# A change to a kernel

A Trainium2 kernel in raw Bass. Each change is traced through the code before it is run; then its result is given, and at the end why.

## The inputs

From the reference program:

~~~python
D_MODEL = 1024
BATCH = 1
SEQ = 256
DEPTH = 1
N_MEM = 256
EPS = 1e-6
NEG = -1e30
A_HEADS = 16
A_HEAD_DIM = 64
A_WIDTH = A_HEADS * A_HEAD_DIM
MOBA_BLOCK = 256
MOBA_TOPK = 3
MOBA_Q_CHUNK = 32
ROPE_THETA = 10000.0
B_HEADS = 8
B_KEY_DIM = 128
B_VAL_DIM = D_MODEL // B_HEADS
B_KEY_WIDTH = B_HEADS * B_KEY_DIM
B_VAL_WIDTH = B_HEADS * B_VAL_DIM
HGRN_CHUNK = 64
X_HEADS = 4
X_HEAD_DIM = D_MODEL // X_HEADS
FFN_HIDDEN = ((8 * D_MODEL + 3 * 256 - 1) // (3 * 256)) * 256
IN_WIDTHS = (A_WIDTH, A_WIDTH, A_WIDTH, B_KEY_WIDTH, B_KEY_WIDTH, B_VAL_WIDTH, B_VAL_WIDTH, D_MODEL, D_MODEL)
IN_WIDTH = A_WIDTH * 3 + B_KEY_WIDTH * 2 + B_VAL_WIDTH * 2 + D_MODEL * 2
DEPTH_2 = 2
CTX_LEN = 256
GRID_W = 64
N_MIXERS = 2
N_LAYERS_A = (DEPTH_2 + 1) // 2
N_LAYERS_B = DEPTH_2 // 2
BRANCH_WIDTH = D_MODEL
DA_HEAD_DIM = 64
DA_HEADS = BRANCH_WIDTH // (2 * DA_HEAD_DIM)
DA_QK_WIDTH = DA_HEADS * 2 * DA_HEAD_DIM
DA_IN_WIDTH = 2 * DA_QK_WIDTH + 2 * BRANCH_WIDTH
def setup_inputs(seed=0):
    out = dict(first_inputs(seed))
    for name, value in second_inputs(seed + 1).items():
        if name != "x":
            out[name + "_2"] = value
    return out
def setup_inputs(seed=0):
    import zlib
    import numpy as np
    out = dict(_drawn_inputs(seed))
    spreads = {}
    factors = {'norm_mix_g': 5.298,
     'hgrn_lb_logits': 2.695,
     'hgrn_norm_g': 7.691,
     'norm_x_g': 8.0,
     'norm_mem_g': 8.0,
     'norm_ffn_g': 3.948,
     'final_norm_g': 2.808,
     'ada_b_2': 2.678,
     'post_g_2': 2.721,
     'a_subln_g_2': 3.35,
     'b_qk_g_2': 8.0}
    for name, (base, spread) in spreads.items():
        noise = np.random.default_rng([zlib.crc32(name.encode()), seed]).standard_normal(out[name].shape)
        drawn = base * np.exp(spread * noise) if base else spread * noise
        out[name] = __import__('jax').numpy.asarray(drawn.astype(out[name].dtype))
    for name, factor in factors.items():
        out[name] = (out[name] * factor).astype(out[name].dtype)
    return out
~~~

## The kernel

This version passes the check below. Parts that the changes do not touch are left out, as marked.

~~~python
import math
from contextlib import ExitStack
import numpy as np
import concourse.bass as bass
from concourse import mybir
F32 = mybir.dt.float32
F32R = mybir.dt.float32r
I32 = mybir.dt.int32
U32 = mybir.dt.uint32
ALU = mybir.AluOpType
ACT = mybir.ActivationFunctionType
AX_X = mybir.AxisListType.X
P = 128
T = 256
D = 1024
DT = D // P
EPS = 1e-6
NEG = -1e30
FFN = 2816
FT = FFN // P
A_HEADS, A_HD = 16, 64
B_HEADS = 8
X_HEADS, X_HD = 4, 256
DA_HEADS, DA_HD = 8, 64
GQ_HEADS, GQ_KV, GQ_HD = 8, 2, 128
# ... lines 26 to 43 left out
def program(nc, dram, out_dram):
    ctx = ExitStack()
    with ctx:
# ... lines 47 to 60 left out
        def slab(name, i, shape, dt=F32, extra=0):
            return place(name, [P] + shape, dt, slab0 + i * SLAB + extra)
# ... lines 63 to 69 left out
        rt = ms
# ... lines 71 to 76 left out
        tab2 = place("tab2", [P, 4, T], F32, hmask_at)
        cs1 = place("cs1", [P, 2, T])
        cols = place("cols", [P, NCOLS])
        ada = place("ada", [P, 48, 2])
# ... lines 81 to 88 left out
        Q, K = slab("Q", 3, [DT, T]), slab("K", 4, [DT, T])
        V = slab("V", 5, [2, D])
        qb, fb, og = slab("qb", 6, [DT, T]), slab("fb", 7, [DT, T]), slab("og", 9, [DT, T])
# ... lines 92 to 98 left out
        qk = [slab("qk0", 5, [2, 4, T]), slab("qk1", 12, [2, 4, T])]
        KX, VX = slab("KX", 13, [DT, T]), slab("VX", 0, [2, D])
        HH, HLo = slab("HH", 7, [DT, T], F32R), slab("HLo", 8, [DT, T], F32R)
        GH, GL = slab("GH", 1, [DT, T], F32R), slab("GL", 2, [DT, T], F32R)
        hres = slab("hres", 3, [DT, T])
        NH, NL = slab("NH", 5, [DT, T], F32R), slab("NL", 6, [DT, T], F32R)
        QX = slab("QX", 7, [DT, T])
# ... lines 106 to 123 stand in the diff
        sc_bank = [psum("score0"), psum("score1")]
        pt_bank, o_bank, sum_bank = psum("pt_bank"), psum("o_bank"), psum("sum_bank")
        hg_banks = [(sc_bank[0], sc_bank[1]), (pt_bank, o_bank)]
        def sem(name):
            return ctx.enter_context(nc.semaphore(name))
# ... lines 129 to 148 left out
        hg_dec, hg_k = sem("hg_dec"), sem("hg_k")
        rot_ready, roped = sem("rot_ready"), sem("roped")
        scored, maxed, exped, probs_ready = (sem(n) for n in ("scored", "maxed", "exped", "probs_ready"))
        transposed, pt_ready, pv_done, heads_out = (sem(n) for n in ("transposed", "pt_ready", "pv_done", "heads_out"))
        gates_ready = sem("gates_ready")
        hg_qk, hg_scored, hg_taken, hg_att, hg_pv, hg_out = (sem(n) for n in
                                                             ("hg_qk", "hg_scored", "hg_taken", "hg_att", "hg_pv", "hg_out"))
        gate_used = sem("gate_used")
        dve_chain, act_chain = sem("dve_chain"), sem("act_chain")
# ... lines 158 to 163 left out
        steps = []
        tiles = []
        n_lin = [0]
        n_split = [0]
        n_ada = [0]
# ... lines 169 to 174 stand in the diff
                k = 0
                while k < kts and part != 1:
                    n = min(DT, kts - k)
                    tile = {"stage": stage, "t": tt, "k": k, "n": n, "kind": kind, "i": len(tiles)}
                    if kind == "split":
                        tile["s"] = n_split[0]
                        n_split[0] += 1
                    else:
                        tile["a"] = n_ada[0]
                        n_ada[0] += 1
                    tiles.append(tile)
                    pieces.append(tile)
                    k += n
            g = n_lin[0]
            n_lin[0] += 1
            stage_last[stage] = g
            slot = len(rot_uses)
            if evac[0] == "silu":
                rot_uses.append(("lin", g + 1))
                n_gate[0] += 1
            elif evac[0] == "zgate":
                n_z[0] += 1
                rot_uses.append(("z", n_z[0]))
            if part == 0:
                n_half[0] += 1
            pos = n_split[0]
            s = {"g": g, "pieces": pieces, "feat": feat, "op": op, "w": width, "evac": evac, "part": part,
                 "t": t, "stage": stage, "pos": pos, "kind": kind, "kts": kts, "half": n_half[0],
                 "slot": slot, "z": n_z[0], "gate": n_gate[0], "first_slot": None if feat or kind != "split" else (pos - 2) % HL}
            assert feat or (pos % 2 == 0)
# ... lines 205 to 211 stand in the diff
            n = n_norm[0]
            n_norm[0] += 1
            return {"n": n, "inv": 1.0 / n_in, "w": W}
        def new_sq(N, k, src, tts, K):
# ... lines 216 to 219 left out
        def sq_step(N, k, src, K=DT, after=None):
            s = new_sq(N, k, src, N["w"] // P, K)
            s["after"] = after
            s["pos"] = n_split[0]
            steps.append(("sq", s))
        def rt_step(N):
            steps.append(("rt", {"N": N, "n": N["n"], "tts": N["w"] // P}))
        def bc_step(N):
            N["r"] = n_bc[0]
            n_bc[0] += 1
            steps.append(("bc", {"N": N, "n": N["n"], "r": N["r"], "tts": N["w"] // P, "w": N["w"]}))
        def bc_with(N):
            lin_s = steps[-1][1]
            bc_step(N)
            lin_s["bc"] = steps.pop()[1]
        def gain_step(k, src, gain, H, L, after=None):
# ... lines 236 to 239 left out
        def shift_step(N, layer, st, src, H, L):
            first = n_op[0]
            n_op[0] += DT
            n_hi[0] += DT
            steps.append(("shift", {"N": N, "layer": layer, "st": st, "src": src, "H": H, "L": L, "op0": first,
                                    "hi0": n_hi[0] - DT, "u0": n_u[0], "pos": n_split[0]}))
            n_u[0] += DT
        def post_step(N, layer, st, y, res, k):
            n_res[0] += 1
            steps.append(("post", {"N": N, "layer": layer, "st": st, "y": y, "res": res, "k": k, "res_n": n_res[0]}))
            return n_res[0]
        lin_sq = [None]
        n_norm, n_sq, n_bc, n_op, n_hi, n_u, n_res, n_gate, n_half = ([0] for _ in range(9))
        units = []
        combos = []
        groups = []
        n_rope = [0]
        def rope_step(dst, halves, cos, sin, after_g=None, after_res=None):
            steps.append(("rope", {"r": n_rope[0], "dst": dst, "half": halves, "cos": cos, "sin": sin,
                                   "after_g": after_g, "after_res": after_res, "slot": len(rot_uses)}))
            n_rope[0] += 1
            rot_uses.append(("rope", n_rope[0]))
        def ada_some(k):
            for _ in range(k):
                if n_ada[0] < 48:
                    lin_step("ada", n_ada[0], DT, True, None, 2, "ada", "ada")
        def attention(new_units, fill):
            todo = []
            for cb in new_units:
                cb["c"] = len(combos)
                combos.append(cb)
                for u in cb["units"]:
                    u["u"] = len(units)
                    u["c"] = cb["c"]
                    units.append(u)
                cb["pvo"], cb["g0"] = len(pvs), len(groups)
                if cb["pv"]:
                    cb["o"] = len(pvs)
                    pvs.append(cb)
                    if cb["last"]:
                        cb["grp"] = len(groups)
                        groups.append(cb)
                todo.append(cb)
            for u in todo[0]["units"]:
                steps.append(("score_mm", u))
                steps.append(("score_exp", u))
            prev = None
            for j, cb in enumerate(todo):
                steps.append(("pscale", cb))
                nxt = todo[j + 1]["units"] if j + 1 < len(todo) else []
                for u in nxt:
                    steps.append(("score_mm", u))
                if prev is not None and prev["pv"]:
                    steps.append(("values", prev))
                fill()
                steps.append(("transp", cb))
                for u in nxt:
                    steps.append(("score_exp", u))
                if prev is not None and prev["pv"]:
                    steps.append(("values_out", prev))
                prev = cb
            steps.append(("values", prev))
            steps.append(("values_out", prev))
        pvs = []
        NX = new_norm(D, T)
        ops = []
# ... lines 306 to 311 left out
        def feat8(stage, op, evac, width=T, kts=DT, fill=None):
            for t in range(8):
                lin_step(stage, t, kts, True, op, width, evac)
                if fill:
                    fill(t)
# ... lines 317 to 339 left out
        def head_a(h):
# ... lines 341 to 346 left out
            vh = [V[:, i, h * 64:h * 64 + 64] for i in range(2)]
# ... lines 348 to 362 left out
        attention([head_a(h) for h in range(A_HEADS)], fill_w)
# ... lines 364 to 375 left out
        ops = []
        for k in range(DT):
            gain_step(k, memT[:, k, :], "norm_mem", MH[:, k, :], ML[:, k, :])
            ops.append(n_op[0])
        MW = operand(MH, ML, ops=ops)
        kv = [("k_x", t, ("R", KX, NM), True) for t in range(8)] + [("v_x", t, ("tok", VX, t, NM), False) for t in range(0, 8, 2)]
# ... lines 382 to 409 stand in the diff
            n_op[0] += 1
# ... lines 411 to 435 stand in the diff
            for dv in range(2):
                for kt in range(2):
                    pv.append((dv * 256, 256, VX[:, kt, h * 256 + dv * 128:h * 256 + dv * 128 + 128],
                               (kt * 256, 256), kt == 0, kt == 1))
            return {"units": [u], "blocks": [(0, 0), (128, 256), (256, 128), (384, 384)], "out": (0, 128), "pv": pv,
# ... lines 441 to 470 stand in the diff
            lin_step("q_2", t, DT, True, W2, 2 * T, ("act", Q2))
            if t:
                rope_step(Q2[:, t - 1, 0:T], 32, tab2[:, 0, :], tab2[:, 1, :], n_lin[0] - 2)
        for t in range(8):
            lin_step("k_2", t, DT, True, W2, 2 * T, ("act", K2))
            rope_step(K2[:, t - 1, 0:T] if t else Q2[:, 7, 0:T], 32, tab2[:, 0, :], tab2[:, 1, :], n_lin[0] - 2)
# ... lines 477 to 482 left out
        def head_da(h):
            made = []
            vh = [V2[:, i, h * 128:h * 128 + 128] for i in range(4)]
            for part in range(3):
                us = []
                for s in range(2):
                    qq = Q2[64 * s:64 * s + 64, h, :]
                    kk_ = K2[64 * s:64 * s + 64, h, :]
                    if part < 2:
                        segs = [(0, 512, None)]
                        mm = [(0, 512, qq[:, part * 128:part * 128 + 128], kk_, True, True)]
                    else:
                        segs = [(0, 256, None), (256, 256, None)]
                        mm = [(i * 256, 256, qq[:, 256 + i * 128:384 + i * 128], kk_[:, 256:512], True, True)
                              for i in range(2)]
                    us.append({"segs": segs, "scale": DA_HD ** -0.5, "rt": None, "mm": mm, "need_g": stage_last["v_2"],
# ... lines 499 to 581 stand in the diff
            made = []
            for part in range(2):
                u = {"segs": [(0, 512, None)], "scale": GQ_HD ** -0.5, "need_g": stage_last["v_3"], "need_rope": roped_3,
                     "rt": rt[:, q_norms[h]["n"], part:part + 1],
# ... lines 586 to 595 stand in the diff
        heads_3 = len(groups)
        feat8("z_3", W3x, ("zgate", QB, BH, BL))
        NZ = new_norm(D, T)
        for t in range(8):
            lin_step("w_out1", t, DT, True, operand(BH, BL), T, ("act", YB))
            sq_step(NZ, t, YB[:, t, :], DT, ("g", n_lin[0] - 1))
        rt_step(NZ)
        bc_step(NZ)
        for k in range(DT):
            last_res = post_step(NZ, 1, 0, YB[:, k, :], X2, k)
        splits = [t for t in tiles if t["kind"] == "split"]
# ... lines 607 to 612 stand in the diff
                s["i"] = s["N"]["rti"] = seen_rt
                seen_rt += 1
            seen_bc += kind == "bc" or "bc" in s
            seen_c += kind == "transp"
            s["combos"] = seen_c
# ... lines 618 to 624 stand in the diff
                uses = len(range(b, g + 1, NLIN))
                if uses:
                    eng.wait_ge(lin_out[b], uses)
        def lin_done(eng, s):
            if s["kind"] == "ada":
                eng.wait_ge(ada_used, s["pieces"][0]["a"] + 1)
            elif s["part"] == 0:
                eng.wait_ge(half_done, s["half"])
            else:
                eng.wait_ge(w_used, s["pos"])
        def source_ready(eng, after, first):
            if after is None:
                eng.wait_ge(x_in, 16)
            elif after == "mem":
# ... lines 639 to 646 stand in the diff
                eng.wait_ge(res_ready, after[1])
            elif after[0] == "heads":
                eng.wait_ge(heads_out, after[1])
        def half_views(i):
            grp, r = divmod(i, ROUNDS)
# ... lines 652 to 658 left out
        def landed(eng, tile):
            eng.wait_ge(w_landed[tile["i"] % RAW], 16 * (tile["i"] // RAW + 1))
        def rot_free(eng, slot):
            if slot >= 2:
                kind, n = rot_uses[slot - 2]
                if kind == "rope":
                    eng.wait_ge(roped, n)
                elif kind == "z":
                    eng.wait_ge(gate_used, n)
                else:
                    eng.wait_ge(lin_out[n % NLIN], n // NLIN + 1)
        block = ctx.enter_context(nc.Block())
        @block.sync
        def _(sp):
            sp.dma_start(cols[:, :], dram["cols"]).then_inc(cols_in, 16)
            sp.dma_start(xT[:, :, :], dram["xT"]).then_inc(x_in, 16)
            for name, dst in (("positions", rot[:, 0, 0:T].bitcast(I32)), ("ident", ident[:, :]),
                              ("ones", ones[:, :]), ("causal", causal[:, :]), ("hmask", hmask[:, :, :])):
                sp.dma_start(dst, dram[name]).then_inc(const_in, 16)
# ... lines 678 to 687 left out
                sp.dma_start(raw[:, i % RAW, 0:n], dram[tile["stage"]][tile["t"], :, tile["k"] * P:tile["k"] * P + n])\
# ... lines 689 to 692 left out
            sp.dma_start(out_dram, X2[:, :, :]).then_inc(stored, 16)
            sp.wait_ge(stored, 16)
        @block.tensor
        def _(pe):
# ... lines 697 to 706 left out
            def products(s):
# ... lines 708 to 720 left out
                if s["stage"] in ("br_attn", "wo_x"):
                    pe.wait_ge(heads_out, s["groups"])
# ... lines 723 to 729 left out
                H, L, wide = op["H"], op["L"], op["wide"]
# ... lines 731 to 740 left out
                for tile in s["pieces"]:
# ... lines 742 to 746 left out
                    for k in range(tile["n"]):
# ... lines 748 to 751 left out
                        if new:
                            pe.wait_ge(op_ready, op["ops"][kk])
# ... lines 754 to 774 left out
            def sq(s):
# ... lines 776 to 796 left out
            def score(u):
                i = u["u"]
                if i >= 2:
                    pe.wait_ge(exped, i - 1)
                if i == A_HEADS:
# ... lines 802 to 808 stand in the diff
            def transp(cb):
                c = cb["c"]
                pe.wait_ge(probs_ready, c + 1)
                if c:
                    pe.wait_ge(pt_ready, c)
                src = probs[:, cb["units"][-1]["u"] % 4, :]
# ... lines 815 to 817 left out
            def values(cb):
                pe.wait_ge(pt_ready, cb["c"] + 1)
                if cb["first"] and cb["g0"]:
                    pe.wait_ge(heads_out, cb["g0"])
# ... lines 822 to 826 left out
            def hform(s):
                i, r = s["i"], s["r"]
                pe.wait_ge(hg_qk, i + 1)
# ... lines 830 to 833 left out
                else:
                    pe.wait_ge(heads_out, att_a_groups)
                if s["grp"] == 1 and r == 1:
                    pe.wait_ge(hg_out, 2)
                banks = hg_banks[i % 2]
                for h in range(4):
                    hh = 4 * s["grp"] + h
                    qv = qk[i % 2][:, 0, h, :]
                    kv_ = kh[:, hh, :] if r < 2 else qk[i % 2][:, 1, h, :]
# ... lines 843 to 851 left out
            def hvalues(s):
                grp = s["grp"]
                after_lin(pe, stage_last["g_b"])
                pe.wait_ge(hg_taken, (grp + 1) * (LEVELS + 2))
# ... lines 856 to 872 left out
        def _(pool):
            nc.gpsimd.memset(mhalf[:, :], -0.5).then_inc(pool_const, 1)
            pool.wait_ge(pool_const, 1)
            for kind, s in steps:
# ... lines 877 to 885 left out
                if kind == "load_again":
                    pool.wait_ge(hg_out, 4)
                    pool.dma_start(hres[:, :, :], dram["xT"]).then_inc(x_again, 16)
                    pool.dma_start(tab2[:, :, :], dram["tab2"]).then_inc(tab_in, 16)
                if kind == "load_ctx":
                    pool.wait_ge(w_used, w_out_pos)
                    pool.dma_start(XC[:, :, :], dram["ctxT"]).then_inc(ctx_in, 16)
                if kind == "hform" and s["r"] >= 2:
                    i, r = s["i"], s["r"]
                    pool.wait_ge(hg_dec, s["grp"] * LEVELS + r - 1)
                    pool.wait_ge(hg_scored, i - 1)
                    half, _f, Bv, _q, kv_, _qd, kd = half_views(i)
                    w = 2 * half if i < 4 else half
                    nc.gpsimd.tensor_tensor(kd[:, :, 0:w], kv_[:, :, 0:w], Bv[:, :, 0:w], ALU.mult).then_inc(hg_k, 1)
        @block.scalar
        def _(act):
# ... lines 902 to 908 left out
            def split(upto, stream):
# ... lines 910 to 929 left out
            def square(s, src, W):
# ... lines 931 to 933 left out
                dst = sqr[:, m % 2, 0:W]
                if len(src.shape) == 3:
                    dst = dst.rearrange("p (h t) -> p h t", h=src.shape[1])
                scal.activation(dst, src, ACT.Square).then_inc(sq_ready, 1)
            def sq(s):
                source_ready(act, s["after"], s["k"] == 0)
                square(s, s["src"], s["N"]["w"])
            def linear(s):
# ... lines 942 to 947 left out
                elif ev[0] == "tok":
# ... lines 949 to 953 left out
                    else:
                        n = ev[3]["n"]
                        act.wait_ge(rt_ready, ev[3]["rti"] + 1)
                        for tt in range(2):
                            ins = scal.activation(ev[1][:, tt, cs], bank[:, tt * 2 * P:(tt + 1) * 2 * P], ACT.Copy,
                                                  scale=rt[:, n, tt:tt + 1])
# ... lines 960 to 968 left out
                elif ev[0] == "qk3":
                    lin_done(act, s)
                    square(s["sq"], bank[:, 0:W], W)
                    scal.activation(ev[1][:, t, 0:W], bank[:, 0:W], ACT.Copy, scale=col(*ev[2])).then_inc(free, 1)
# ... lines 973 to 978 left out
            def gain(s):
# ... lines 980 to 983 left out
                scal.activation(s["H"], s["src"], ACT.Copy, scale=col(s["gain"], s["k"])).then_inc(op_hi, 1)
            def shift(s):
                if s["pos"]:
                    act.wait_ge(w_used, s["pos"])
                for k in range(DT):
                    act.wait_ge(u_ready, s["u0"] + k + 1)
                    scal.activation(s["H"][:, s["st"], k, :], probs[:, k % 2, 0:T], ACT.Identity,
                                    bias=ada[:, 24 * s["layer"] + k, s["st"]:s["st"] + 1]).then_inc(op_hi, 1)
            def rope(s):
# ... lines 993 to 1002 left out
            def score(u):
# ... lines 1004 to 1007 left out
                for j, (c0, w, mask) in enumerate(u["segs"]):
                    dst = probs[:, i % 4, c0:c0 + w]
                    ins = scal.activation(dst, dst if mask is not None else sc_bank[i % 2][:, c0:c0 + w], ACT.Exp,
                                          bias=stat[:, 0, i % 4, j:j + 1],
                                          scale=u["scale"] if u["rt"] is None else stat[:, 3, i % 4, 0:1],
                                          accum_out=stat[:, 1, i % 4, j:j + 1])
                ins.then_inc(exped, 1)
            def transp(cb):
# ... lines 1016 to 1018 left out
                for src, dst, cs in cb["copies"]:
                    src = pt_bank[:, src]
                    if cs is not None:
                        dst = dst[:, cb["c"] % 2, cs]
                    else:
                        src = src.rearrange("p (a n) -> p a n", a=dst.shape[1])
                    scal.copy(dst, src).then_inc(pt_ready, 1)
            def hvalues(s):
                for j in range(2):
                    act.wait_ge(hg_pv, 2 * s["grp"] + j + 1)
                    a = 4 * s["grp"] + 2 * j
                    scal.copy(qb[:, a:a + 2, :], sc_bank[j][:, :].rearrange("p (h t) -> p h t", h=2))\
                        .then_inc(hg_out, 1)
# ... lines 1032 to 1038 left out
                        pos += tile["kind"] == "split"
# ... lines 1040 to 1045 left out
        def _(dve):
# ... lines 1047 to 1053 left out
            def split(upto, stream):
# ... lines 1055 to 1066 left out
            def setup(s):
                dve.wait_ge(const_in, 80)
                vec.tensor_scalar(lamt[:, 5:6], col("subln"), 1.0 - LAM_INIT, None, ALU.mult)
                chain(vec.tensor_copy(cs1[:, 0, :], rot[:, 0, 0:T].bitcast(I32)))
                chain(vec.tensor_scalar(rot[:, 1, 0:T], cs1[:, 0, :], col("invfreq"), None, ALU.mult))
                for j, shift in ((0, 0.25), (1, 0.0)):
                    ang, turns, dst = rot[:, 1, 0:T], rot[:, 1, T:2 * T], cs1[:, j, :]
# ... lines 1074 to 1080 left out
                    chain(vec.tensor_scalar(dst, dst, PI_F, -PI_F, ALU.min, ALU.max)) if j == 0 else \
                        vec.tensor_scalar(dst, dst, PI_F, -PI_F, ALU.min, ALU.max).then_inc(tables, 1)
# ... lines 1083 to 1096 left out
                vec.tensor_scalar(lamt[:, 4:5], lamt[:, 4:5], -LAM_INIT, None, ALU.add).then_inc(tables, 1)
            def two_parts(H, L, src):
                chain(vec.tensor_copy(H, src))
                return vec.tensor_sub(L, src, H.bitcast(F32))
            def r_of(N, w):
# ... lines 1102 to 1107 stand in the diff
                bank = lin[g % NLIN]
                free = lin_out[g % NLIN]
                if ev[0] in ("act", "tok", "qk3"):
                    return
                lin_done(dve, s)
                if ev == "ada":
                    vec.tensor_scalar(ada[:, t, :], bank[:, 0:2], col("ada_b", t), None, ALU.add).then_inc(free, 1)
                elif ev[0] == "R":
                    vec.tensor_mul(ev[1][:, t, :], bank[:, 0:W], r_of(ev[2], W)).then_inc(free, 1)
                elif ev[0] == "silu":
                    rot_free(dve, s["slot"])
                    vec.tensor_mul(rot[:, s["slot"] % 2, 0:W], bank[:, 0:W], r_of(ev[2], W)).then_inc(free, 1)
                elif ev[0] == "up":
# ... lines 1121 to 1124 left out
                    two_parts(FH[:, t, :], FL[:, t, :], r).then_inc(free, 1)
                elif ev[0] == "zgate":
                    O_, H, L = ev[1:]
# ... lines 1128 to 1130 left out
                    two_parts(H[:, t, :], L[:, t, :], r).then_inc(gate_used, 1)
# ... lines 1132 to 1146 left out
            def bc(s):
                N, w = s["N"], s["tts"]
                dve.wait_ge(rt_ready, N["rti"] + 1)
# ... lines 1150 to 1163 left out
            def gain(s):
                dve.wait_ge(op_hi, s["hi"])
                vec.scalar_tensor_tensor(s["L"], s["src"], col(s["gain"], s["k"]), s["H"].bitcast(F32), ALU.mult,
                                         ALU.subtract).then_inc(op_ready, 1)
            def shift(s):
                r = r_of(s["N"], T)
                j0, st = 24 * s["layer"], s["st"]
# ... lines 1171 to 1178 left out
                for k in range(DT + 1):
# ... lines 1180 to 1182 left out
                        vec.scalar_tensor_tensor(probs[:, k % 2, 0:T], s["src"][:, k, :], coef[:, 0, k:k + 1], r,
                                                 ALU.mult, ALU.mult).then_inc(u_ready, 1)
                    if k:
                        j = k - 1
                        dve.wait_ge(op_hi, s["hi0"] + k)
                        vec.scalar_tensor_tensor(s["L"][:, st, j, :], probs[:, j % 2, 0:T], ada[:, j0 + j, st:st + 1],
                                                 s["H"][:, st, j, :].bitcast(F32), ALU.add, ALU.subtract)\
# ... lines 1190 to 1196 stand in the diff
                    if s["res_n"] > 1:
                        dve.wait_ge(res_ready, s["res_n"] - 1)
                    dve.wait_ge(transposed, s["combos"])
                    chain(vec.tensor_mul(coef[:, 1, :], ada[:, j0 + 16:j0 + 24, st], colr(f"post{s['layer']}")))
                u = probs[:, 2 + k % 2, 0:T]
                chain(vec.scalar_tensor_tensor(u, s["y"], coef[:, 1, k:k + 1], r, ALU.mult, ALU.mult))
                vec.tensor_add(s["res"][:, k, :], s["res"][:, k, :], u).then_inc(res_ready, 1)
            def final(s):
# ... lines 1205 to 1207 left out
                vec.scalar_tensor_tensor(X2[:, k, :], hres[:, k, :], col("final", k), r_of(s["N"], T), ALU.mult,
                                         ALU.mult).then_inc(res_ready, 1)
            def headn(s):
                w = s["N"]["w"]
                r = r_of(s["N"], w)
                if s["gain"] is None:
# ... lines 1214 to 1220 stand in the diff
            def hgate(s):
                pr = s["pr"]
                r = r_of(s["N"], 512)
                dve.wait_ge(hg_out, 4)
                for j in range(2):
                    h = 2 * pr + j
# ... lines 1227 to 1231 left out
                two_parts(HH[:, two, :], HLo[:, two, :], qb[:, two, :]).then_inc(op_ready, 1)
            def rope(s):
# ... lines 1234 to 1237 left out
                vec.tensor_mul(s["dst"], s["dst"], s["cos"])
                chain(vec.tensor_mul(r, r, s["sin"]))
                vec.tensor_add(s["dst"], s["dst"], r).then_inc(roped, 1)
            def score(u):
# ... lines 1242 to 1245 left out
                for j, (c0, w, mask) in enumerate(u["segs"]):
                    src = sc_bank[i % 2][:, c0:c0 + w]
# ... lines 1248 to 1256 left out
                if u["rt"] is None:
                    vec.tensor_scalar(m, m, -u["scale"], None, ALU.mult).then_inc(maxed, 1)
                else:
                    dve.wait_ge(rt_ready, seen_rt_q)
                    vec.tensor_scalar(stat[:, 3, i % 4, 0:1], u["rt"], u["scale"], None, ALU.mult)
                    vec.tensor_scalar(m, m, -u["scale"], u["rt"], ALU.mult, ALU.mult).then_inc(maxed, 1)
# ... lines 1263 to 1283 left out
            def values(cb):
# ... lines 1285 to 1288 left out
                if ev[0] == "split":
# ... lines 1290 to 1294 left out
                    ins.then_inc(heads_out, 1)
                else:
                    vec.tensor_copy(ev[1], o_bank[:, 0:ev[2]]).then_inc(heads_out, 1)
            def hprep(s):
# ... lines 1299 to 1304 left out
            def hform(s):
                i, r, grp = s["i"], s["r"], s["grp"]
# ... lines 1307 to 1309 left out
                if i == 1:
                    after_lin(dve, g_br_attn)
                sc = P ** -0.5
                if r == 0:
# ... lines 1314 to 1319 stand in the diff
                half, Fv, Bv, qv, kv_, qd, _kd = half_views(i)
                lo = 0 if i < 4 or r == 1 else half
                vec.scalar_tensor_tensor(qd[:, :, lo:2 * half], qv[:, :, lo:2 * half], sc, Fv[:, :, lo:2 * half],
                                         ALU.mult, ALU.mult).then_inc(hg_qk, 1)
# ... lines 1324 to 1331 left out
                dve.wait_ge(hg_qk, i + 1)
                vec.tensor_mul(Fv[:, :, half:2 * half], Fv[:, :, half:2 * half], end1).then_inc(hg_dec, 1)
                dve.wait_ge(hg_dec, grp * LEVELS + r)
            def htake(s):
                i, r, grp = s["i"], s["r"], s["grp"]
# ... lines 1337 to 1351 left out
                                                  banks[j][:, :].rearrange("p (a n) -> p a n", n=P))
                    else:
                        ins = vec.tensor_copy(probs[:, 2, 2 * j * P:(2 * j + 2) * P].rearrange("p (a n) -> p a n", n=P),
                                              banks[j][:, :].rearrange("p (a n) -> p a n", n=2 * P)[:, :, 0:P])
# ... lines 1356 to 1362 stand in the diff
                    for tile in s["pieces"]:
                        split(pos + LOOK, tile["i"])
                        pos += tile["kind"] == "split"
                        stream = tile["i"] + 1
                else:
                    split(pos + LOOK, stream)
# ... lines 1369 to 1375 left out
def constants():
# ... lines 1377 to 1387 left out
    tok = np.arange(T)
# ... lines 1389 to 1431 left out
    arrays["ada"] = np.concatenate([tiled(a["ada_w_2"][i]) for i in range(2)])
# ... lines 1433 to 1440 left out
~~~

## The check

Each version is built for the chip and then run in the instruction-level simulator with its race detector on. The run must end, and the outputs must be finite and agree with the reference within bounds. A version can fail by a data race, a semaphore race, a deadlock, NaN or inf, wrong values, a read of memory that it has not written, or a refusal by the build. The simulator fills memory that was never written with NaN and refuses most reads of bytes that still belong to an earlier tile.

## Change 1, to the kernel above

~~~diff
--- before.py
+++ after.py
@@ -106,18 +106,18 @@
         CH, CL = slab("CH", 8, [DT, T], F32R), slab("CL", 9, [DT, T], F32R)
         FH, FL = slab("FH", 7, [FT, T], F32R), slab("FL", 10, [FT, T], F32R)
         X2, XC = slab("X2", 0, [DT, T]), slab("XC", 1, [DT, T])
-        WH, WL = slab("WH", 6, [2, DT, T], F32R), slab("WL", 8, [2, DT, T], F32R)
-        wideT = slab("wideT", 4, [2, 4, 512])
-        Q2, K2 = slab("Q2", 10, [DT, 2 * T]), slab("K2", 12, [DT, 2 * T])
-        V2 = slab("V2", 2, [4, D])
-        ZH, ZL = slab("ZH", 12, [DT, 2 * T], F32R), slab("ZL", 2, [DT, 2 * T], F32R)
-        Y2 = slab("Y2", 6, [DT, 2 * T])
+        WH, WL = slab("WH", 12, [2, DT, T], F32R), slab("WL", 3, [2, DT, T], F32R)
+        wideT = [slab("wideT0", 2, [4, 512]), slab("wideT1", 5, [4, 512])]
+        Q2, K2 = slab("Q2", 10, [DT, 2 * T]), slab("K2", 8, [DT, 2 * T])
+        V2 = slab("V2", 6, [4, D])
+        ZH, ZL = slab("ZH", 8, [DT, 2 * T], F32R), slab("ZL", 6, [DT, 2 * T], F32R)
+        Y2 = slab("Y2", 12, [DT, 2 * T])
         QB = slab("QB", 10, [DT, T])
         KB = slab("KB", 11, [GQ_KV, 2 * T])
         VB = slab("VB", 11, [4, GQ_KV * GQ_HD], F32, SLAB // 2)
-        BH, BL = slab("BH", 12, [DT, T], F32R), slab("BL", 13, [DT, T], F32R)
-        YB = slab("YB", 6, [DT, T])
-        W3H, W3L = slab("W3H", 2, [2, DT, T], F32R), slab("W3L", 8, [2, DT, T], F32R)
+        BH, BL = slab("BH", 8, [DT, T], F32R), slab("BL", 9, [DT, T], F32R)
+        YB = slab("YB", 12, [DT, T])
+        W3H, W3L = slab("W3H", 6, [2, DT, T], F32R), slab("W3L", 3, [2, DT, T], F32R)
         def psum(name):
             return ctx.enter_context(nc.psum_tensor(name, [P, 512], F32))
         lin = [psum(f"lin{i}") for i in range(NLIN)]
@@ -169,6 +169,12 @@
         n_z = [0]
         rot_uses = []
         stage_last = {}
+        lin_of = {}
+        pending = []
+        defer = [False]
+        def evac_pending():
+            while pending:
+                steps.append(("evac", pending.pop(0)))
         def lin_step(stage, t, kts, feat, op, width, evac, kind="split", part=None):
             pieces = []
             for tt in ([t] if feat else [t, t + 1]):
@@ -205,7 +211,11 @@
             if evac[0] == "qk3":
                 s["sq"] = new_sq(evac[3], 0, None, width // P, 1)
                 lin_sq[0] = s["sq"]
+            s["later"] = defer[0]
             steps.append(("lin", s))
+            lin_of[stage, t] = g
+            if defer[0]:
+                pending.append(s)
         def operand(H, L, wide=False, ops=None):
             return {"H": H, "L": L, "wide": wide, "ops": ops}
         def new_norm(n_in, W):
@@ -382,28 +392,37 @@
         ROUNDS = LEVELS + 2
         def hform(i):
             steps.append(("hform", {"grp": i // ROUNDS, "r": i % ROUNDS, "i": i}))
+        def hg_norm(pr):
+            N = new_norm(P, 512)
+            sq_step(N, 0, qb[:, 2 * pr:2 * pr + 2, :], 1, ("hg", 2 * (pr // 2) + 2))
+            hg_norms.append(N)
+            rt_step(N)
+        hg_norms = []
+        defer[0] = True
         hform(0)
         for i in range(2 * ROUNDS):
             if i + 1 < 2 * ROUNDS:
                 hform(i + 1)
+            steps.append(("htake", {"grp": i // ROUNDS, "r": i % ROUNDS, "i": i}))
+            evac_pending()
             if kv:
                 n, t, ev, feat = kv.pop(0)
                 lin_step(n, t, DT, feat, MW, T, ev)
                 if n == "k_x" and t == 0:
                     bc_with(NM)
+                ada_some(1)
             else:
                 ada_some(2)
-            steps.append(("htake", {"grp": i // ROUNDS, "r": i % ROUNDS, "i": i}))
             if i % ROUNDS == ROUNDS - 1:
                 steps.append(("hvalues", {"grp": i // ROUNDS}))
+            if i in (ROUNDS, ROUNDS + 1):
+                hg_norm(i - ROUNDS)
+        evac_pending()
+        defer[0] = False
         steps.append(("load_again", {}))
-        hg_norms = []
-        for pr in range(4):
-            N = new_norm(P, 512)
-            sq_step(N, 0, qb[:, 2 * pr:2 * pr + 2, :], 1, "hg")
-            hg_norms.append(N)
-            rt_step(N)
-            ada_some(1)
+        hg_norm(2)
+        hg_norm(3)
+        ada_some(6)
         ops = []
         for pr, N in enumerate(hg_norms):
             bc_step(N)
@@ -411,25 +430,31 @@
             steps.append(("hgate", {"N": N, "pr": pr}))
             ops += [n_op[0]] * 2
         feat8("br_hgrn", operand(HH, HLo, ops=ops), ("gate_b", None))
-        def residual(stage, op, kts, gain, H, L, W2=None):
+        def residual(stage, op, kts, gain, H, L, beside=None):
             N = new_norm(D, T)
             ops = []
             for t in range(8):
                 lin_step(stage, t, kts, True, op, T, ("add", hres))
-                sq_step(N, t, hres[:, t, :], DT, ("g", n_lin[0] - 1))
+                if t == 0 and beside:
+                    beside()
+                sq_step(N, t, hres[:, t, :], DT, ("g", lin_of[stage, t]))
                 if gain:
                     gain_step(t, hres[:, t, :], gain, H[:, t, :], L[:, t, :], ("g", n_lin[0] - 1))
                     ops.append(n_op[0])
             rt_step(N)
+            ada_some(3 if gain else 0)
             return N, operand(H, L, ops=ops) if gain else None
         N3, op3 = residual("w_out", operand(GH, GL), DT, "norm_x", NH, NL)
         steps.append(("load_ctx", {}))
-        for t in range(8):
-            lin_step("q_x", t, DT, True, op3, T, ("R", QX, N3))
-            if t == 0:
-                bc_with(N3)
+        q_todo = list(range(8))
+        def q_x():
+            lin_step("q_x", q_todo.pop(0), DT, True, op3, T, ("R", QX, N3))
+        q_x()
+        bc_with(N3)
+        for _ in range(3):
+            q_x()
         def head_x(h):
-            u = {"segs": [(0, 256, None), (256, 256, None)], "scale": X_HD ** -0.5, "rt": None, "need_g": stage_last["q_x"],
+            u = {"segs": [(0, 256, None), (256, 256, None)], "scale": X_HD ** -0.5, "rt": None, "need_q": 2 * h + 1,
                  "mm": [(s * 256, 256, QX[:, 2 * h + k, s * 128:s * 128 + 128], KX[:, 2 * h + k, :], k == 0, k == 1)
                         for s in range(2) for k in range(2)]}
             pv = []
@@ -441,30 +466,40 @@
                     "copies": [(slice(0, 512), probsT, slice(0, 512))], "first": True, "last": True,
                     "evac": ("split", [(CH[:, 2 * h + dv, :], CL[:, 2 * h + dv, :], slice(dv * 256, dv * 256 + 256))
                                        for dv in range(2)])}
-        attention([head_x(h) for h in range(X_HEADS)], lambda: ada_some(3))
+        def fill_x():
+            if q_todo:
+                q_x()
+                q_x()
+                ada_some(1)
+            else:
+                ada_some(5)
+        attention([head_x(h) for h in range(X_HEADS)], fill_x)
         N4, op4 = residual("wo_x", operand(CH, CL), DT, "norm_ffn", NH, NL)
         for t in range(FT):
             lin_step("gate", t, DT, True, op4, T, ("silu", None, N4))
             if t == 0:
                 bc_with(N4)
             lin_step("up", t, DT, True, op4, T, ("up", None, N4))
-        N5, _ = residual("ffn_out", operand(FH, FL), FT, None, None, None)
+        ada_some(48)
+        g_ada = stage_last["ada"]
+        NP = [new_norm(D, T), new_norm(D, T)]
+        for k in range(DT):
+            sq_step(NP[1], k, XC[:, k, :], DT, "ctx")
+        rt_step(NP[1])
+        ops_c = []
+        def ctx_norm():
+            bc_step(NP[1])
+            shift_step(NP[1], 0, 1, XC, WH, WL)
+            ops_c.extend(n_op[0] - DT + k + 1 for k in range(DT))
+        N5, _ = residual("ffn_out", operand(FH, FL), FT, None, None, None, ctx_norm)
         bc_step(N5)
-        NP = [new_norm(D, T), new_norm(D, T)]
         for k in range(DT):
             n_res[0] += 1
             steps.append(("final", {"N": N5, "k": k, "res_n": n_res[0]}))
             sq_step(NP[0], k, X2[:, k, :], DT, ("res", n_res[0]))
         rt_step(NP[0])
-        ada_some(48)
-        g_ada = stage_last["ada"]
-        for k in range(DT):
-            sq_step(NP[1], k, XC[:, k, :], DT, "ctx")
-        rt_step(NP[1])
-        ops = []
-        for st, src in ((0, X2), (1, XC)):
-            bc_step(NP[st])
-            shift_step(NP[st], 0, st, src, WH, WL)
+        bc_step(NP[0])
+        shift_step(NP[0], 0, 0, X2, WH, WL)
         ops2 = [n_op[0] - DT + k + 1 for k in range(DT)]
         W2 = operand(WH, WL, True, ops2)
         for t in range(8):
@@ -499,83 +534,103 @@
                                "need_rope": roped_2})
                 if part < 2:
                     blocks = [(kt * 128, kt * 128) for kt in range(4)]
-                    copies = [(slice(0, 512), wideT[:, h % 2, :, part * 128:part * 128 + 128], None)]
+                    copies = [(slice(0, 512), wideT[h % 2][:, :, part * 128:part * 128 + 128], None)]
                 else:
                     blocks = [(0, 0), (128, 256), (256, 128), (384, 384)]
-                    copies = [(slice(0, 512), wideT[:, h % 2, 2:4, 256:512], None)]
+                    copies = [(slice(0, 512), wideT[h % 2][:, 2:4, 256:512], None)]
                 pv = []
                 if part == 2:
                     for n, kt in enumerate((2, 3, 0, 1)):
                         w = 512 if kt >= 2 else 256
-                        pv.append((0, w, vh[kt], wideT[:, h % 2, kt, 0:w], n == 0, n == 3))
+                        pv.append((0, w, vh[kt], wideT[h % 2][:, kt, 0:w], n == 0, n == 3))
                 made.append({"units": us, "blocks": blocks, "out": (0, 128), "pv": pv, "copies": copies, "head": h,
                              "first": True, "last": True, "evac": ("copy", Q2[:, h, :], 512)})
             return made
-        attention([c for h in range(DA_HEADS) for c in head_da(h)], lambda: None)
-        heads_2 = len(groups)
+        heads_before = len(groups)
         sub = []
-        for h in range(DA_HEADS):
+        fills = [0]
+        def sub_norm(h):
             N = new_norm(P, 512)
             sub.append(N)
-            sq_step(N, 0, Q2[:, h, :], 1, ("heads", heads_2 - DA_HEADS + h + 1))
+            sq_step(N, 0, Q2[:, h, :], 1, ("heads", heads_before + h + 1))
             rt_step(N)
         def sub_apply(h):
             bc_step(sub[h])
             n_res[0] += 1
-            steps.append(("headn", {"N": sub[h], "dst": Q2[:, h, :], "gain": ("subln", 0), "res_n": n_res[0]}))
+            steps.append(("headn", {"N": sub[h], "dst": Q2[:, h, :], "gain": ("subln", 0), "res_n": n_res[0],
+                                    "heads": heads_before + h + 1}))
+        def fill_da():
+            h, part = divmod(fills[0], 3)
+            fills[0] += 1
+            if part == 1 and h >= 1:
+                sub_norm(h - 1)
+            if part == 2 and h >= 1:
+                sub_apply(h - 1)
+        attention([c for h in range(DA_HEADS) for c in head_da(h)], fill_da)
+        sub_norm(DA_HEADS - 1)
         for t in range(8):
-            sub_apply(t)
             lin_step("z_2", t, DT, True, W2, 2 * T, ("zgate", Q2, ZH, ZL))
-        feat8("w_out0", operand(ZH, ZL), ("act", Y2), 2 * T)
-        NY = [new_norm(D, T), new_norm(D, T)]
-        for st in range(2):
-            for k in range(DT):
-                sq_step(NY[st], k, Y2[:, k, st * T:(st + 1) * T], DT, ("g", n_lin[0] - 1))
-            rt_step(NY[st])
+            if t == 0:
+                sub_apply(DA_HEADS - 1)
+        NY = new_norm(D, 2 * T)
+        for t in range(8):
+            lin_step("w_out0", t, DT, True, operand(ZH, ZL), 2 * T, ("act", Y2))
+            sq_step(NY, t, Y2[:, t, :], DT, ("g", n_lin[0] - 1))
+        rt_step(NY)
         NQ = [new_norm(D, T), new_norm(D, T)]
         ops3 = []
-        for st in range(2):
+        def add_y(st, ks):
             res = XC if st else X2
-            bc_step(NY[st])
-            for k in range(DT):
-                r = post_step(NY[st], 0, st, Y2[:, k, st * T:(st + 1) * T], res, k)
+            for k in ks:
+                r = post_step(NY, 0, st, Y2[:, k, st * T:(st + 1) * T], res, k)
                 sq_step(NQ[st], k, res[:, k, :], DT, ("res", r))
-            rt_step(NQ[st])
+            if ks[-1] == DT - 1:
+                rt_step(NQ[st])
+        def norm_q(st):
             bc_step(NQ[st])
-            shift_step(NQ[st], 1, st, res, W3H, W3L)
+            shift_step(NQ[st], 1, st, XC if st else X2, W3H, W3L)
             ops3.append([n_op[0] - DT + k + 1 for k in range(DT)])
+        bc_step(NY)
+        add_y(0, range(DT))
+        norm_q(0)
         W3x = operand(W3H, W3L, False, ops3[0])
-        W3 = operand(W3H, W3L, True, ops3[1])
         q_norms = [new_norm(P, T) for _ in range(GQ_HEADS)]
         k_norms = [new_norm(P, 2 * T) for _ in range(GQ_KV)]
+        late = None
+        def finish(late):
+            if late is None:
+                return
+            steps.append(("sqmm", late["sq"]))
+            rt_step(late["N"])
+            if late["t"] is not None:
+                rope_step(QB[:, late["t"], :], 64, tab2[:, 2, :], tab2[:, 3, :], late["g"])
         def q_tile(t):
             lin_step("q_3", t, DT, True, W3x, T, ("qk3", QB, ("qk_g", 0), q_norms[t]))
-            return steps[-1][1]["sq"], q_norms[t], n_lin[0] - 1
+            finish(late)
+            return {"sq": lin_sq[0], "N": q_norms[t], "g": n_lin[0] - 1, "t": t}
+        for t in range(2):
+            late = q_tile(t)
+        finish(late)
         late = None
-        def finish(late):
-            steps.append(("sqmm", late[0]))
-            rt_step(late[1])
-            if late[2] is not None:
-                rope_step(QB[:, late[0]["t"], :], 64, tab2[:, 2, :], tab2[:, 3, :], late[2])
-        for t in range(GQ_HEADS):
-            now = q_tile(t)
-            now[0]["t"] = t
-            if late:
-                finish(late)
-            late = now
+        add_y(1, range(DT))
+        norm_q(1)
+        W3 = operand(W3H, W3L, True, ops3[1])
+        for t in range(2, 6):
+            late = q_tile(t)
         for t in range(GQ_KV):
             lin_step("k_3", t, DT, True, W3, 2 * T, ("qk3", KB, ("qk_g", 1), k_norms[t]))
             finish(late)
-            late = (lin_sq[0], k_norms[t], None)
-        for part in range(2):
-            lin_step("v_3", 0, DT, False, W3, 2 * T, ("tok", VB, 0, None), "split", part)
-            if part == 0:
-                finish(late)
+            late = {"sq": lin_sq[0], "N": k_norms[t], "t": None}
+        for t in range(6, 8):
+            late = q_tile(t)
+        finish(late)
         for t in range(GQ_KV):
             bc_step(k_norms[t])
             n_res[0] += 1
             steps.append(("headn", {"N": k_norms[t], "dst": KB[:, t, :], "gain": None, "res_n": n_res[0]}))
             rope_step(KB[:, t, 0:T], 64, tab2[:, 2, :], tab2[:, 3, :], None, n_res[0])
+        for part in range(2):
+            lin_step("v_3", 0, DT, False, W3, 2 * T, ("tok", VB, 0, None), "split", part)
         roped_3 = n_rope[0]
         def head_gq(h):
             kv_ = h // (GQ_HEADS // GQ_KV)
@@ -586,10 +641,10 @@
                      "mm": [(0, 512, QB[:, h, part * 128:part * 128 + 128], KB[:, kv_, :], True, True)]}
                 pv = []
                 if part == 1:
-                    pv = [(0, 256, VB[:, kt, kv_ * 128:kv_ * 128 + 128], wideT[:, h % 2, kt, 0:256], kt == 0, kt == 3)
+                    pv = [(0, 256, VB[:, kt, kv_ * 128:kv_ * 128 + 128], wideT[h % 2][:, kt, 0:256], kt == 0, kt == 3)
                           for kt in range(4)]
                 made.append({"units": [u], "blocks": [(kt * 128, kt * 128) for kt in range(4)], "out": (0, 128),
-                             "pv": pv, "copies": [(slice(0, 512), wideT[:, h % 2, :, part * 128:part * 128 + 128], None)],
+                             "pv": pv, "copies": [(slice(0, 512), wideT[h % 2][:, :, part * 128:part * 128 + 128], None)],
                              "head": h, "first": True, "last": True, "evac": ("copy", QB[:, h, :], T)})
             return made
         attention([c for h in range(GQ_HEADS) for c in head_gq(h)], lambda: None)
@@ -607,6 +662,8 @@
         assert n_norm[0] <= 40
         done_groups = seen_rt = seen_bc = seen_c = 0
         for kind, s in steps:
+            if kind == "evac":
+                continue
             if kind in ("sq", "sqmm", "bc") or "bc" in s:
                 (s["bc"] if "bc" in s else s).update(n_rt=seen_rt, n_bc=seen_bc)
             if kind == "rt":
@@ -618,7 +675,7 @@
             s["groups"] = done_groups
             if kind == "values_out" and s["last"]:
                 done_groups += 1
-        seen_rt_q = q_norms[-1]["rti"] + 1
+        seen_rt_q = max(n["rti"] for n in q_norms + k_norms) + 1
         w_out_pos = max(s["pos"] for k, s in steps if k == "lin" and s["stage"] == "w_out")
         def after_lin(eng, g):
             for b in range(NLIN):
@@ -639,8 +696,8 @@
                 eng.wait_ge(mem_in, 16)
             elif after == "ctx":
                 eng.wait_ge(ctx_in, 16)
-            elif after == "hg":
-                eng.wait_ge(hg_out, 4)
+            elif after[0] == "hg":
+                eng.wait_ge(hg_out, after[1])
             elif after[0] == "g":
                 after_lin(eng, after[1])
             elif after[0] == "res":
@@ -802,7 +859,7 @@
                     pe.wait_ge(hg_out, 4)
                 if "need_rope" in u:
                     pe.wait_ge(roped, u["need_rope"])
-                after_lin(pe, u["need_g"])
+                after_lin(pe, lin_of["q_x", u["need_q"]] if "need_q" in u else u["need_g"])
                 for c0, w, q_, k_, st, sp_ in u["mm"]:
                     last = nc.tensor.matmul(sc_bank[i % 2][:, c0:c0 + w], q_, k_, start=st, stop=sp_)
                 last.then_inc(scored, 1)
@@ -1102,6 +1159,9 @@
                 dve.wait_ge(rstd_ready, N["r"] + 1)
                 return rstd[:, N["r"] % 2, 0:w]
             def linear(s):
+                if not s["later"]:
+                    evacuate(s)
+            def evacuate(s):
                 if "bc" in s:
                     bc(s["bc"])
                 g, ev, t, W = s["g"], s["evac"], s["t"], s["w"]
@@ -1190,7 +1250,7 @@
                             .then_inc(op_ready, 1)
             def post(s):
                 k, st = s["k"], s["st"]
-                r = r_of(s["N"], T)
+                r = r_of(s["N"], s["N"]["w"])[:, st * T:(st + 1) * T]
                 if k == 0:
                     after_lin(dve, stage_last["w_out1" if s["layer"] else "w_out0"])
                     j0 = 24 * s["layer"]
@@ -1214,7 +1274,7 @@
                     after_lin(dve, stage_last["k_3"])
                     vec.tensor_mul(s["dst"], s["dst"], r).then_inc(res_ready, 1)
                 else:
-                    dve.wait_ge(heads_out, heads_2)
+                    dve.wait_ge(heads_out, s["heads"])
                     vec.scalar_tensor_tensor(s["dst"], s["dst"], lamt[:, 5:6], r, ALU.mult, ALU.mult)\
                         .then_inc(res_ready, 1)
                 dve.wait_ge(res_ready, s["res_n"])
@@ -1314,6 +1374,7 @@
                     vec.tensor_scalar(qk[i % 2][:, 0, :, :], qb[:, hs, :], sc, None, ALU.mult).then_inc(hg_qk, 1)
                     if i:
                         dve.wait_ge(hg_k, key_rounds(i))
+                        dve.wait_ge(hg_qk, i)
                     chain(vec.tensor_copy(decF[:, :, :], fb[:, hs, :]))
                     chain(vec.memset(decB[:, :, :], 1.0))
                     return
@@ -1356,7 +1417,7 @@
                 ins.then_inc(hg_taken, 1)
             do = {"setup": setup, "lin": linear, "rt": rt_, "bc": bc, "cosr": cosr, "gain": gain, "shift": shift,
                   "post": post, "final": final, "headn": headn, "hgate": hgate, "score_exp": score, "pscale": prob,
-                  "values_out": values, "rope": rope, "hprep": hprep, "hform": hform, "htake": htake}
+                  "values_out": values, "rope": rope, "hprep": hprep, "hform": hform, "htake": htake, "evac": evacuate}
             pos = stream = 0
             for kind, s in steps:
                 if kind == "lin":
~~~

### Trace

1. The hunks in order.
 - Slabs: WH to 12-13, WL to 3-4, wideT split over 2 and 5, K2 to 8-9, V2 to 6-7, ZH to 8-9, ZL to 6-7, Y2 to 12-13, BH/BL to 8/9, YB to 12, W3H to 6-7, W3L to 3-4.
 - `lin_step`: `lin_of`, `pending`, `defer`, "evac" steps on `lin` banks.
 - HGRN loop: `htake` earlier, one `ada` per kv step, `hg_norm(0/1)` inside; `("hg", n)` on `hg_out`.
 - `residual`: `beside`, extra `ada`.
 - `q_x`: four tiles before cross attention, four in its fills; `need_q`.
 - Context norm (`NP[1]`) beside `ffn_out`; `ops_c` is never read.
 - Sub-norms moved into the DA attention; NY becomes one 512-wide norm; `q_3`/`k_3`/`v_3` reordered; `post` slices r.
 - `hform` gets `dve.wait_ge(hg_qk, i)`; `headn` waits `s["heads"]`; `seen_rt_q` is a max.

2. Slab size is 8 x 256 x 4 = 8192 bytes. FH is 22 KiB, so slabs 7 to 9.75; FL is 10 to 12.75. Does WH at 12 hit FL while `ffn_out` runs? `ctx_norm` runs after `ffn_out` t=0 with st=1: `s["H"][:, 1]` is slab 13 and `L[:, 1]` is slab 4. FL stops inside 12 and hres is only 3. KX in 13 was last read by cross scores; ACT's `act.wait_ge(w_used, s["pos"])` covers `ffn_out` t=0, which the PE finishes after those scores. DVE writes L only after `op_hi`. The overlap is avoided by the st index.

3. Then st=0 writes WH slab 12 and WL slab 3. Its pos counts all of `ffn_out`, so FL is finished. Slab 3 is hres: `final` reads hres on DVE and increments `res_ready`; the squares of X2 wait for it, and `r_of(NP[0])` follows those squares. hres's own squares precede N5's rt. No reader remains.

4. The wide operand takes `ops2` from st=0, now traced last. `op_ready` is raised in DVE order, so those counts exceed every one of st=1's. `k_3` uses `ops3[1]` and `q_3` `ops3[0]`, each the last part its matmuls need.

5. DA layout: Q2 is 10-11, K2 8-9, V2 6-7, wideT 2 and 5, WH 12-13, WL 3-4, X2 0, XC 1: all disjoint. `z_2` then writes ZH over K2 and ZL over V2; DVE's `lin_done` waits `w_used` for z_2, and the Trainium skill's TensorE page says matmuls start and complete in program order, so earlier scores and values are done. Y2 over WH needs `w_out0`, which needs every ZH, hence all of z_2. W3H over ZL has `shift`'s pos wait past `w_out0`; W3L over WL is later than z_2. YB over Y2 comes after both `post` passes. GQ wideT (2, 5) misses W3L (3, 4).

6. Deferred evacuation. Five named PSUM banks besides `lin` leave NLIN at most 3; take 3. Iteration i issues lins 2i and 2i+1 and evacuates 2i-2 and 2i-1 before them. PE's lin 2i needs 2i-3 (evacuated at i-1), lin 2i+1 needs 2i-2 (evacuated at i, after `htake(i)`). `htake(i)` needs PE `hform(i)`, issued in iteration i-1. First trip: lins 0 and 1 have free banks. Middle, i=5: lin 11 needs lin 8, evacuated after `htake(5)`. Last: the final `evac_pending()` empties the list. No cycle over banks.

7. `v_x` has evac "tok": DVE's `evacuate` returns and ACT frees the bank at the lin step. Could an increment of `lin_out` be met out of turn by two engines? The PE does not refill a bank before its earlier use is freed, so increments stay ordered per bank.

8. `bc_with(NM)` follows its lin at once, so `steps[-1]` is the lin. DVE's part runs in the evac of iteration 1. Would the PE, waiting for it, block DVE? Before it DVE has `hform(2)`, which needs slot reuse after `hform(0)`, and `htake(1)`, which needs `hform(1)`; both PE forms precede the lin. What remains is the weight lookahead of `split(pos + LOOK, stream)`: a raw slot that needs `ada` 0 consumed would sit behind the PE's bc. The limits in `split`, LOOK, RAW and the place of PE's bc are left out, so no cycle is established.

9. The annotation loop skips "evac", so `combos`, `groups` and bc's `n_bc` are not overwritten. The dispatch of unknown kinds on PE and ACT is left out; "load_again" already passes through the same lists without an entry in DVE's `do`.

10. `hg_norm(0)` at i=ROUNDS reads qb heads 0-1 and waits `hg_out` 2*(0//2)+2 = 2, raised by group 0's `hvalues` at ROUNDS-1. pr=2 waits 4. DVE's rt needs PE's sq after lins already unblocked by iteration i's evac.

11. `hform` r=0 for group 1 overwrites decF/decB; `hg_qk` i is incremented by the previous `hform`, already issued on DVE, so the wait ends and orders its reads.

12. Cross attention: before it q_x 0-3. Score of head 1 at j=0 needs tile 3, head 2 at j=1 needs 5 (fill j=0), head 3 at j=2 needs 7 (fill j=1). `lin_of["q_x", need_q]` is resolved when the engine body runs, after all tiles exist. N3's rstd slot stays valid, as the next bc is N4's. NH is rewritten only from `wo_x`, after those matmuls.

13. DA fills: at j=3h+1, `sub_norm(h-1)`. Head h-1's `values_out` was traced at j=3h, giving `heads_out` heads_before+h, the count waited. At j=3h+2, `sub_apply(h-1)` multiplies Q2 after `r_of`, hence after ACT's square read. Head 7: sub_norm after attention, apply after z_2 t=0, whose zgate reads only head 0; zgate t=7 follows. `res_n` counts follow step order.

14. NY: w=512 with K=8. Does accumulating four columns break the written bits? The rule in the Trainium skill's PSUM page clears a whole bank on a start flag; the passing D norms already accumulate two token tiles over eight k, so a start per column would already lose sums. The matmul lines of `sq` are left out, and no printed limit is two. rstd: NY takes slot a, NQ[0] a+1, add_y(1) still reads a, NQ[1] takes a+2 only afterwards. The slice `[:, st*T:(st+1)*T]` matches.

15. `q_3` run: q0, q1 (finish 0), finish 1; then q2 (late None), q3..q5, k0 finishes q5, k1 finishes k0, q6 finishes k1, q7 finishes q6, finish q7. Ten sqmm, each once, at most one square ahead in `sqr`'s two halves. `roped_3` counts all ropes; `seen_rt_q` covers q7. Norm count is 33, under 40.

16. No printed line yields a fault. The riskiest new access is the context shift writing WH/WL beside `ffn_out`, closed by the st=1 slabs (13 and 4) and `act.wait_ge(w_used, s["pos"])`. Leftover risk is a cycle at the deferred bc of k_x. The forecast is that the version passes.

Verdict before the run: it passes the check (chance of passing: 66 in 100).

### Result

The version passed the check.

## Why change 1 passed

A near version failed with a data race:

~~~text
RaceCondition: Single-core race (core 0)
WRITE(decF_91) without proper synchronization with prior op READ(decF_91) which is DVE instruction #441, but this WRITE is only synchronized with DVE instructions through #438.
[cut]
~~~

From that version to this one:

~~~diff
--- before.py
+++ after.py
@@ -436,10 +436,10 @@
             for t in range(8):
                 lin_step(stage, t, kts, True, op, T, ("add", hres))
-                sq_step(N, t, hres[:, t, :], DT, ("g", n_lin[0] - 1))
+                if t == 0 and beside:
+                    beside()
+                sq_step(N, t, hres[:, t, :], DT, ("g", lin_of[stage, t]))
                 if gain:
                     gain_step(t, hres[:, t, :], gain, H[:, t, :], L[:, t, :], ("g", n_lin[0] - 1))
                     ops.append(n_op[0])
-                if t == 0 and beside:
-                    beside()
             rt_step(N)
             ada_some(3 if gain else 0)
@@ -553,5 +553,5 @@
             N = new_norm(P, 512)
             sub.append(N)
-            sq_step(N, 0, Q2[:, h, :], 1, ("heads", heads_before + 3 * h + 3))
+            sq_step(N, 0, Q2[:, h, :], 1, ("heads", heads_before + h + 1))
             rt_step(N)
         def sub_apply(h):
@@ -559,5 +559,5 @@
             n_res[0] += 1
             steps.append(("headn", {"N": sub[h], "dst": Q2[:, h, :], "gain": ("subln", 0), "res_n": n_res[0],
-                                    "heads": heads_before + 3 * h + 3}))
+                                    "heads": heads_before + h + 1}))
         def fill_da():
             h, part = divmod(fills[0], 3)
@@ -1375,4 +1375,5 @@
                     if i:
                         dve.wait_ge(hg_k, key_rounds(i))
+                        dve.wait_ge(hg_qk, i)
                     chain(vec.tensor_copy(decF[:, :, :], fb[:, hs, :]))
                     chain(vec.memset(decB[:, :, :], 1.0))
~~~

The most easily broken place is the reset of `decF` at group 1's r = 0 `hform` (i = ROUNDS). The round before reads `decF` through `Fv` in the `scalar_tensor_tensor` that ends `.then_inc(hg_qk, 1)`. Each `hform` raises `hg_qk` once, so `dve.wait_ge(hg_qk, i)` before `chain(vec.tensor_copy(decF...` covers all i earlier rounds.

Without that line, the near version's race detector reported a write of `decF_91` ordered only through DVE #438 against the read at #441. That read is likely the previous round's; the message gives no source line.

The kernel before the change lacked the wait too. There, each `lin` except the "tok" tiles of `v_x`, which ACT evacuates, was evacuated on DVE straight after `hform(i + 1)`. For a split tile, `lin_done` waits for `w_used` from a product that the PE issues after `pe.wait_ge(hg_qk, i + 1)`. That likely ordered the read indirectly. With `defer`, the evacuated `lin` comes from an earlier iteration, so this cover is gone.

The deciding rule comes from the message: DVE program order alone does not order this write after the read. The Trainium skill's VectorE page reports stale same-engine read-after-write without a semaphore, but gives no measurement for write-after-read. The near version's effect on a chip is not run.

The trace in hindsight. The forecast was right. Step 11 decided it: it cites `hg_qk` i and the reads of `decF`, the very pair that the near version left unordered. It does not say why the wait became necessary, namely that deferring took away the evacuation's indirect order. Step 16 named the context shift as riskiest; the near run shows a failure at `decF` instead.

Recounted: 22 KiB for FH, 33 norms (counting NM, whose `new_norm` call is left out), ten `sqmm`.

Step 6 guessed NLIN = 3. Steps 8, 9 and 14 rested on left-out lines: the weight lookahead, dispatch of "evac", and the matmuls of `sq`. The pass settles these doubts for this simulator run, including the possible cycle at the deferred bc of `k_x`, but not for the chip.

To carry over. When work is deferred or reordered on an engine, check which waits in the moved code indirectly ordered a later overwrite of a reused buffer, and whether a direct wait on the last reader's semaphore, with the right count, replaces them.
